# Input projection: first activation chunk and `w_in` prefetched during the preparation phase, with the weight load split by output kind

A Trainium2 kernel in raw Bass, reviewed for correctness before it was run.

## The reference

~~~python
import math
import jax, jax.numpy as jnp
from jax import lax
import numpy as np
D_MODEL = 1024
BATCH = 1
SEQ = 2048
DEPTH = 1
DEC_BATCH = 8
DEC_SEQ = 4
PAST_LEN = 8192
PAGE_SIZE = 128
HEAD_DIM = 64
D_SB = D_MODEL // 2
H_SB = D_SB // HEAD_DIM
CH_MLP = 128
D_MLP = D_MODEL - D_SB
G_MLP = D_MLP // CH_MLP
D_MIX = D_SB + D_MLP
D_IN = 3 * D_SB + 2 * D_MLP
CHUNK = 128
Q_BLOCK = 128
D_FF = 2816
CONV_W = 3
N_MOD = 6
SB_BIAS_INIT = -8.0
EPS = 1e-6
kernel_name = 'hymba_style_stickbreak_gmlp_convffn_step'
def rms_norm(x, g):
    xf = x.astype(jnp.float32)
    y = xf * lax.rsqrt(jnp.mean(xf * xf, axis=-1, keepdims=True) + EPS)
    return (y * g.astype(jnp.float32)).astype(x.dtype)
def _sb_block(q_blk, qpos_blk, k, v, k_pos, sb_bias):
    z = jnp.einsum('bqhd,bkhd->bhqk', q_blk.astype(jnp.float32), k.astype(jnp.float32)) * (HEAD_DIM ** -0.5)
    z = z + sb_bias.astype(jnp.float32)[None, :, None, None]
    mask = k_pos[None, :] < qpos_blk[:, None]
    log1m = jnp.where(mask, jax.nn.log_sigmoid(-z), 0.0)
    suffix = lax.cumsum(log1m, axis=3, reverse=True)
    between = jnp.concatenate([suffix[..., 1:], jnp.zeros_like(suffix[..., :1])], axis=-1)
    a = jnp.where(mask, jnp.exp(jax.nn.log_sigmoid(z) + between), 0.0)
    return jnp.einsum('bhqk,bkhd->bqhd', a, v.astype(jnp.float32)).astype(v.dtype)
def stick_breaking(q, k, v, q_pos, k_pos, sb_bias):
    b, tq, h, dh = q.shape
    qb = min(Q_BLOCK, tq)
    nb = -(-tq // qb)
    pad = nb * qb - tq
    qp = jnp.pad(q, ((0, 0), (0, pad), (0, 0), (0, 0)))
    pp = jnp.pad(q_pos, (0, pad))
    qs = qp.reshape(b, nb, qb, h, dh).transpose(1, 0, 2, 3, 4)
    ps = pp.reshape(nb, qb)
    out = lax.map(lambda a: _sb_block(a[0], a[1], k, v, k_pos, sb_bias), (qs, ps))
    out = out.transpose(1, 0, 2, 3, 4).reshape(b, nb * qb, h, dh)
    return out[:, :tq]
def chunk_spatial_gate(u, vn, w_s, b_s):
    b, t, g, c = u.shape
    nc = -(-t // CHUNK)
    pad = nc * CHUNK - t
    vp = jnp.pad(vn, ((0, 0), (0, pad), (0, 0), (0, 0))).reshape(b, nc, CHUNK, g, c)
    causal = jnp.tril(jnp.ones((CHUNK, CHUNK), dtype=bool))
    w = jnp.where(causal[None], w_s, 0.0)
    mixed = jnp.einsum('gts,bnsgc->bntgc', w, vp) + b_s.T[None, None, :, :, None]
    mixed = mixed.reshape(b, nc * CHUNK, g, c)[:, :t]
    return u * mixed
def decoder_layer(x, c, past_k, past_v, conv_buf, q_pos, k_pos,
                  norm1_g, norm2_g, w_ada, b_ada, w_in, q_norm_g, k_norm_g, sb_bias, v_norm_g,
                  w_s, b_s, w_out, w_up, conv_w, conv_b, w_down):
    bsz, t, _ = x.shape
    mod = (jax.nn.silu(c) @ w_ada + b_ada).reshape(bsz, N_MOD, 1, D_MODEL)
    shift1, scale1, gate1, shift2, scale2, gate2 = [mod[:, i] for i in range(N_MOD)]
    h = rms_norm(x, norm1_g) * (1 + scale1) + shift1
    proj = h @ w_in
    q, k, v, u, vg = jnp.split(proj, [D_SB, 2 * D_SB, 3 * D_SB, 3 * D_SB + D_MLP], axis=-1)
    q = rms_norm(q.reshape(bsz, t, H_SB, HEAD_DIM), q_norm_g)
    k = rms_norm(k.reshape(bsz, t, H_SB, HEAD_DIM), k_norm_g)
    v = v.reshape(bsz, t, H_SB, HEAD_DIM)
    if past_k is None:
        k_all, v_all = k, v
    else:
        k_all = jnp.concatenate([past_k.astype(k.dtype), k], axis=1)
        v_all = jnp.concatenate([past_v.astype(v.dtype), v], axis=1)
    o_sb = stick_breaking(q, k_all, v_all, q_pos, k_pos, sb_bias).reshape(bsz, t, D_SB)
    u = jax.nn.gelu(u).reshape(bsz, t, G_MLP, CH_MLP)
    vn = rms_norm(jax.nn.gelu(vg).reshape(bsz, t, G_MLP, CH_MLP), v_norm_g)
    o_mlp = chunk_spatial_gate(u, vn, w_s, b_s).reshape(bsz, t, D_MLP)
    x = x + gate1 * (jnp.concatenate([o_sb, o_mlp], axis=-1) @ w_out)
    h2 = rms_norm(x, norm2_g) * (1 + scale2) + shift2
    up = h2 @ w_up
    buf = jnp.concatenate([conv_buf.astype(up.dtype), up], axis=1)
    conv = conv_b + sum(conv_w[i] * buf[:, i:i + t] for i in range(CONV_W))
    g_ff, v_ff = jnp.split(conv, 2, axis=-1)
    x = x + gate2 * ((jax.nn.silu(g_ff) * v_ff) @ w_down)
    return x, k, v, vn, buf[:, -(CONV_W - 1):]
def setup_inputs(seed: int = 0) -> dict:
    key = jax.random.key(seed)
    ks = jax.random.split(key, 24)
    n_pages = PAST_LEN // PAGE_SIZE
    n_used = DEC_BATCH * n_pages
    n_pool = n_used + (n_used + 3) // 4
    nrm = jax.random.normal
    f32 = jnp.float32
    return {
        'x_prompt': nrm(ks[0], (BATCH, SEQ, D_MODEL), f32),
        'x_sample': nrm(ks[1], (DEC_BATCH, DEC_SEQ, D_MODEL), f32),
        'c_prompt': nrm(ks[2], (BATCH, D_MODEL), f32),
        'c_sample': nrm(ks[3], (DEC_BATCH, D_MODEL), f32),
        'cache_k': nrm(ks[4], (DEPTH, n_pool, PAGE_SIZE, H_SB, HEAD_DIM), f32),
        'cache_v': nrm(ks[5], (DEPTH, n_pool, PAGE_SIZE, H_SB, HEAD_DIM), f32),
        'state_conv': nrm(ks[6], (DEPTH, DEC_BATCH, CONV_W - 1, 2 * D_FF), f32),
        'page_table': jax.random.permutation(ks[7], n_pool)[:n_used].reshape(DEC_BATCH, n_pages).astype(jnp.int32),
        'norm1_g': 1.0 + 0.02 * nrm(ks[8], (DEPTH, D_MODEL), f32),
        'norm2_g': 1.0 + 0.02 * nrm(ks[9], (DEPTH, D_MODEL), f32),
        'w_ada': 0.5 * D_MODEL ** -0.5 * nrm(ks[10], (DEPTH, D_MODEL, N_MOD * D_MODEL), f32),
        'b_ada': 0.02 * nrm(ks[11], (DEPTH, N_MOD * D_MODEL), f32),
        'w_in': D_MODEL ** -0.5 * nrm(ks[12], (DEPTH, D_MODEL, D_IN), f32),
        'q_norm_g': 1.0 + 0.02 * nrm(ks[13], (DEPTH, HEAD_DIM), f32),
        'k_norm_g': 1.0 + 0.02 * nrm(ks[14], (DEPTH, HEAD_DIM), f32),
        'sb_bias': SB_BIAS_INIT + 0.5 * nrm(ks[23], (DEPTH, H_SB), f32),
        'v_norm_g': 1.0 + 0.02 * nrm(ks[15], (DEPTH, G_MLP, CH_MLP), f32),
        'w_s': CHUNK ** -0.5 * nrm(ks[16], (DEPTH, G_MLP, CHUNK, CHUNK), f32),
        'b_s': 1.0 + 0.1 * nrm(ks[17], (DEPTH, G_MLP, CHUNK), f32),
        'w_out': D_MIX ** -0.5 * nrm(ks[18], (DEPTH, D_MIX, D_MODEL), f32),
        'w_up': D_MODEL ** -0.5 * nrm(ks[19], (DEPTH, D_MODEL, 2 * D_FF), f32),
        'conv_w': CONV_W ** -0.5 * nrm(ks[20], (DEPTH, CONV_W, 2 * D_FF), f32),
        'conv_b': 0.02 * nrm(ks[21], (DEPTH, 2 * D_FF), f32),
        'w_down': D_FF ** -0.5 * nrm(ks[22], (DEPTH, D_FF, D_MODEL), f32),
    }
def reference(x_prompt, x_sample, c_prompt, c_sample, cache_k, cache_v, state_conv, page_table,
              norm1_g, norm2_g, w_ada, b_ada, w_in, q_norm_g, k_norm_g, sb_bias, v_norm_g,
              w_s, b_s, w_out, w_up, conv_w, conv_b, w_down):
    bp, tp, _ = x_prompt.shape
    db, ts, _ = x_sample.shape
    n_pages = page_table.shape[1]
    past_len = n_pages * PAGE_SIZE
    pos_p = jnp.arange(tp, dtype=jnp.int32)
    qpos_s = past_len + jnp.arange(ts, dtype=jnp.int32)
    kpos_s = jnp.arange(past_len + ts, dtype=jnp.int32)
    zero_buf = jnp.zeros((bp, CONV_W - 1, 2 * D_FF), x_prompt.dtype)
    yp, ys = x_prompt, x_sample
    kp_l, vp_l, ks_l, vs_l, gv_l, cp_l, cs_l = [], [], [], [], [], [], []
    for l in range(DEPTH):
        weights = (norm1_g[l], norm2_g[l], w_ada[l], b_ada[l], w_in[l], q_norm_g[l], k_norm_g[l],
                   sb_bias[l], v_norm_g[l], w_s[l], b_s[l], w_out[l], w_up[l], conv_w[l], conv_b[l],
                   w_down[l])
        yp, kp, vp, _, cbp = decoder_layer(yp, c_prompt, None, None, zero_buf, pos_p, pos_p, *weights)
        past_k = cache_k[l][page_table].reshape(db, past_len, H_SB, HEAD_DIM)
        past_v = cache_v[l][page_table].reshape(db, past_len, H_SB, HEAD_DIM)
        ys, ksn, vsn, gvs, cbs = decoder_layer(ys, c_sample, past_k, past_v, state_conv[l],
                                               qpos_s, kpos_s, *weights)
        kp_l.append(kp); vp_l.append(vp); ks_l.append(ksn); vs_l.append(vsn)
        gv_l.append(gvs); cp_l.append(cbp); cs_l.append(cbs)
    k_prompt = jnp.stack(kp_l)
    v_prompt = jnp.stack(vp_l)
    k_sample = jnp.stack(ks_l)
    v_sample = jnp.stack(vs_l)
    gmlp_v_sample = jnp.stack(gv_l)
    conv_prompt = jnp.stack(cp_l)
    conv_sample = jnp.stack(cs_l)
    return (yp, ys, k_prompt, v_prompt, k_sample, v_sample, gmlp_v_sample, conv_prompt, conv_sample)
_drawn_inputs = setup_inputs
def setup_inputs(seed=0):
    import zlib
    import numpy as np
    out = dict(_drawn_inputs(seed))
    spreads = {}
    factors = {'cache_k': 8.0,
     'cache_v': 8.0,
     'norm1_g': 2.974,
     'norm2_g': 8.318,
     'q_norm_g': 8.0,
     'k_norm_g': 7.886,
     'sb_bias': 4.58,
     'v_norm_g': 8.252,
     'b_s': 3.68,
     'conv_b': 8.0}
    for name, (base, spread) in spreads.items():
        noise = np.random.default_rng([zlib.crc32(name.encode()), seed]).standard_normal(out[name].shape)
        drawn = base * np.exp(spread * noise) if base else spread * noise
        out[name] = __import__('jax').numpy.asarray(drawn.astype(out[name].dtype))
    for name, factor in factors.items():
        out[name] = (out[name] * factor).astype(out[name].dtype)
    return out
~~~

## The kernel before

This version passed the check below.

Parts that the change does not touch are left out, as marked.

~~~python
import concourse.bass as bass
from concourse import mybir
from contextlib import ExitStack
F32 = mybir.dt.float32
BF16 = mybir.dt.bfloat16
I32 = mybir.dt.int32
ALU = mybir.AluOpType
ACT = mybir.ActivationFunctionType
AX = mybir.AxisListType
P = 128
D = 1024
KT = D // P
SEQ = 2048
NSEQ, TS = 8, 4
S = NSEQ * TS
H, HD = 8, 64
DSB = H * HD
HP = H // 2
G = 4
DIN = 3 * DSB + 2 * G * P
DFF = 2816
FT = DFF // P
NPAGE = 64
CT = 512
NCH = SEQ // CT
TT = CT // P
EPS = 1e-6
NEG = -1.0e30
QK_SCALE = HD ** -0.5
def rows(ap):
    return ap.rearrange("(r p) -> r p", p=P)
def prepare(nc, sem, a, k, w_in, w_in_loaded):
    with ExitStack() as ctx:
        def sb(name, shape, dt=F32):
            return ctx.enter_context(nc.sbuf_tensor(name, shape, dt))
        c_rows = sb("c_rows", [9, D])
        c_sig = sb("c_sig", [9, D])
        cT = sb("cT", [P, KT, 32])
        wada = sb("wada", [P, 2, 6 * D])
        vec = sb("vec", [P, 3, P])
        vecT = k["vecT"]
        ws_sb = sb("ws_sb", [P, G, P])
        mod_rows = sb("mod_rows", [P, 3, 512])
        gate_cols = sb("gate_cols", [P, 2, KT, P + S])
        pT = ctx.enter_context(nc.psum_tensor("prep_pT", [P, 2, 512], F32))
        pT2 = ctx.enter_context(nc.psum_tensor("prep_pT2", [P, 512], F32))
        pMod = ctx.enter_context(nc.psum_tensor("prep_pMod", [P, 3, 512], F32))
        pGate = ctx.enter_context(nc.psum_tensor("prep_pGate", [P, 2, 512], F32))
        small_loaded, c_loaded, c_silu = sem("small_loaded"), sem("c_loaded"), sem("c_silu")
        consts_filled, consts_made = sem("consts_filled"), sem("consts_made")
        wada_loaded = [sem("wada_loaded0"), sem("wada_loaded1")]
        tposed, tpose_read = sem("prep_transposed"), sem("prep_transpose_read")
# ... lines 53 to 55 left out
        acc, ident, wsT, wd = k["mod"], k["ident"], k["wsT"], k["wd"]
        block = ctx.enter_context(nc.Block())
        @block.sync
        def _(sp):
# ... lines 60 to 71 left out
            for kt in range(KT):
                if kt >= 2:
                    sp.wait_ge(mod_part, kt - 1)
                src = a["w_ada"][0].rearrange("(t p) n -> t p n", p=P)[kt]
                sp.dma_start(wada[:, kt % 2, :], src).then_inc(wada_loaded[kt % 2], 16)
            small(k["qg"][0:64, :], a["q_norm_g"][0].rearrange("(d a) -> d a", a=1))
            small(k["qg"][64:128, :], a["q_norm_g"][0].rearrange("(d a) -> d a", a=1))
            small(k["kg"][:], a["k_norm_g"][0:1, :].to_broadcast([P, HD]))
            small(k["vg"][:].rearrange("p g c -> p (g c)"),
                  a["v_norm_g"][0].rearrange("g (a c) -> a (g c)", a=1).to_broadcast([P, G * P]))
            small(k["bs"][:].rearrange("p g c -> p (g c)"),
                  a["b_s"][0].rearrange("g (a c) -> a (g c)", a=1).to_broadcast([P, G * P]))
            small(k["bias"][:, 0, :], a["sb_bias"][0:1, :].to_broadcast([P, H]))
            for r in range(0, P, 32):
                for t in range(TS):
                    small(k["bias_s"][r + t:r + 32:TS, 0:1], a["sb_bias"][0].rearrange("(h a) -> h a", a=1))
            small(k["pt"][:], a["page_table"].rearrange("(a b) n -> a (b n)", a=1))
            sp.wait_ge(ws_masked, 2)
            for b in range(NSEQ):
                sp.dma_start(wd[TS * b:TS * b + TS, :, TS * b:TS * b + TS], wsT[0:TS, :, 0:TS]).then_inc(wd_loaded, 16)
            sp.dma_start(w_in[:], a["w_in"][0].rearrange("(t p) n -> p t n", p=P)).then_inc(w_in_loaded, 16)
            sp.wait_ge(small_loaded, 16 * (14 + 4 * TS))
            sp.wait_ge(wd_loaded, 16 * NSEQ)
        @block.gpsimd
        def _(pool):
            pool.memset(ident[:], 0.0).then_inc(consts_filled, 1)
            pool.memset(k["mask"][:], 0.0).then_inc(consts_filled, 1)
            pool.memset(k["mask_s"][:], 0.0).then_inc(consts_filled, 1)
            pool.memset(wd[:], 0.0).then_inc(consts_filled, 1)
            pool.memset(k["eps"][:], EPS)
            pool.wait_ge(consts_filled, 4)
            pool.affine_select(out=ident[:], in_=ident[:], compare_op=ALU.not_equal, fill=1.0, base=0,
                               pattern=[[-1, P]], channel_multiplier=1).then_inc(consts_made, 1)
            pool.affine_select(out=k["mask"][:], in_=k["mask"][:], compare_op=ALU.is_gt, fill=NEG, base=0,
                               pattern=[[-1, P]], channel_multiplier=1).then_inc(consts_made, 1)
            pool.affine_select(out=k["mask_s"][:], in_=k["mask_s"][:], compare_op=ALU.is_gt, fill=NEG, base=0,
                               pattern=[[0, 32], [1, TS]], channel_multiplier=-1).then_inc(consts_made, 1)
            pool.wait_ge(consts_made, 3)
            pool.tensor_copy(k["ident_b"][:], ident[:]).then_inc(consts_made, 1)
            pool.wait_ge(tpose_read, 1 + 3 + 1)
            pool.affine_select(out=wsT[:], in_=wsT[:], compare_op=ALU.is_ge, fill=0.0, base=0,
# ... lines 113 to 203 left out
def constants(nc, ctx):
    def sb(name, shape, dt=F32):
        return ctx.enter_context(nc.sbuf_tensor("k_" + name, shape, dt))
    return {
        "ident": sb("ident", [P, P]), "ident_b": sb("ident_b", [P, P], BF16),
        "mask": sb("mask", [P, P], BF16), "mask_s": sb("mask_s", [TS, P]),
        "mod": sb("mod", [P, 48, 9]), "gain": sb("gain", [P, 2, KT, 9]),
        "vecT": sb("vecT", [P, 240]),
        "bias": sb("bias", [P, 2, H]), "bias_s": sb("bias_s", [P, 2]), "pt": sb("pt", [1, NSEQ * NPAGE], I32),
        "eps": sb("eps", [P, 1]),
        "gate_p": sb("gate_p", [P, 2, D]), "gate_s": sb("gate_s", [S, 2, D]),
    }
def input_constants(nc, ctx):
    def sb(name, shape, dt=F32):
        return ctx.enter_context(nc.sbuf_tensor("k_" + name, shape, dt))
    return {"wsT": sb("wsT", [P, G, P]), "wd": sb("wd", [S, G, S]), "qg": sb("qg", [P, 1]), "kg": sb("kg", [P, HD]),
            "vg": sb("vg", [P, G, P]), "bs": sb("bs", [P, G, P])}
def chunk_banks(nt):
    return ([("q", t) for t in range(nt)] + [("k", t) for t in range(nt)] + [("u", g) for g in range(G)]
            + [("g", t) for t in range(nt)] + [("v", t) for t in range(nt)])
def project_in(nc, sem, a, k, w, w_loaded, dr, out):
    with ExitStack() as ctx:
        def sb(name, shape, dt=F32):
            return ctx.enter_context(nc.sbuf_tensor("in_" + name, shape, dt))
        x, xn = sb("x", [P, TT, D]), sb("xn", [P, TT, D])
        hT = sb("hT", [P, KT, CT])
        sq, gsq = sb("sq", [P, DSB]), sb("gsq", [P, DSB])
        ss = sb("ss", [P, TT])
        root, rstd = sb("root", [P, TT]), sb("rstd", [P, TT])
        hss, hroot, hrstd = sb("hss", [P, H]), sb("hroot", [P, H]), sb("hrstd", [P, H])
        qn, kraw, kn = sb("qn", [P, 2, DSB]), sb("kraw", [P, DSB]), sb("kn", [P, 2, DSB])
        tq = sb("tq", [P, 2, HP, P])
        vo = sb("vo", [P, 2, DSB])
        uT = sb("uT", [P, G, CT])
        gv, gn, vn = sb("gv", [P, DSB]), sb("gn", [P, DSB]), sb("vn", [P, 2, DSB])
        mixed, om = sb("mixed", [P, G, P]), sb("om", [P, 2, G, P])
        pA = ctx.enter_context(nc.psum_tensor("in_pA", [P, 2, 512], F32))
        pT = ctx.enter_context(nc.psum_tensor("in_pT", [P, 2, 512], F32))
        pM = ctx.enter_context(nc.psum_tensor("in_pM", [P, 512], F32))
        pT2 = ctx.enter_context(nc.psum_tensor("in_pT2", [P, 512], F32))
        x_loaded = [sem(f"x_loaded{t}") for t in range(TT)]
        squared, rooted, scaled = sem("x_squared"), sem("x_rooted"), sem("rstd_ready")
        xn_ready, xT_done = sem("xn_ready"), sem("xT_done")
        hT_dve, hT_act, hT_raw = sem("hT_dve"), sem("hT_act"), sem("hT_raw")
        done = {n: sem("proj_done_" + n) for n in "qkugv"}
        read = {n: sem("proj_read_" + n) for n in "qkugv"}
        sq_ready, hss_ready, hroot_ready, hrstd_ready = sem("sq_ready"), sem("hss_ready"), sem("hroot_ready"), sem("hrstd_ready")
        gsq_ready, kraw_ready, kn_ready = sem("gsq_ready"), sem("kraw_ready"), sem("kn_ready")
        gn_ready, vn_ready = sem("gn_ready"), sem("vn_ready")
        qkT_done, qkT_read = sem("qkT_done"), sem("qkT_read")
        mix_done, mix_read, mixed_ready, om_ready = sem("mix_done"), sem("mix_read"), sem("mixed_ready"), sem("om_ready")
        tq_stored = [sem("tq_stored0"), sem("tq_stored1")]
        kn_stored = [sem("kn_stored0"), sem("kn_stored1")]
        vo_stored = [sem("vo_stored0"), sem("vo_stored1")]
        om_stored = [sem("om_stored0"), sem("om_stored1")]
        vn_stored = sem("vn_stored")
        SQ = 3 * TT
        def stat(c, kind, t, nt):
            return SQ * c + {"q": 0, "k": nt, "g": 2 * nt}[kind] + t + 1
        def banks_before(bank, nt):
            order = chunk_banks(nt)
            at = order.index(bank)
            return order[at - 2] if at >= 2 else None
        def count(c, kind, t):
            return (G if kind == "u" else TT) * c + t + 1
        block = ctx.enter_context(nc.Block())
        @block.sync
        def _(sp):
            def load_x(c, R, nt, before=None):
                for t in range(nt):
                    if before is not None:
                        sp.wait_ge(xn_ready, TT * before + t + 1)
                    if R == P:
                        src = a["x_prompt"][0].rearrange("(n p) d -> n p d", p=P)[bass.ds(TT * c + t, 1), :, :]
                        src = src.rearrange("n p d -> p (n d)")
                    else:
                        src = a["x_sample"].rearrange("b s d -> (b s) d")
                    sp.dma_start(x[0:R, t, :], src).then_inc(x_loaded[t], 16)
            def store(c, R, nt):
                pre = nt == 1
                for kind, t in chunk_banks(nt):
                    if R == P:
                        tok = bass.ds(TT * c + t, 1)
                        rows_of = lambda o: out[o][0, 0].rearrange("(n p) h e -> n p (h e)", p=P)[tok, :, :]\
                            .rearrange("n p e -> p (n e)")
                        cols_of = lambda o, r0: dr[o][r0:r0 + DSB, 0:SEQ].rearrange("(r p) (n q) -> p r n q", p=P, q=P)[:, :, tok, :]\
                            .rearrange("p r n q -> p r (n q)")
                    else:
                        rows_of = lambda o: out[o][0].rearrange("b s h e -> (b s) (h e)")
                        cols_of = lambda o, r0: dr[o][r0:r0 + DSB, SEQ:SEQ + S].rearrange("(r p) q -> p r q", p=P)
                    if kind in "qk":
                        j = (nt * (kind == "k") + t) % 2
                        if kind == "k":
                            sp.wait_ge(kn_ready, TT * c + t + 1)
                            sp.dma_start(rows_of("k_s" if pre else "k_p"), kn[0:R, t % 2, :]).then_inc(kn_stored[t % 2], 16)
                        sp.wait_ge(qkT_read, 2 * TT * c + nt * (kind == "k") + t + 2)
                        sp.dma_start(cols_of("qT" if kind == "q" else "kT", 0), tq[:, j, :, 0:R]).then_inc(tq_stored[j], 16)
                    if kind == "g":
                        if pre:
                            sp.wait_ge(vn_ready, TT * c + t + 1)
                            sp.dma_start(out["gv_s"][0].rearrange("b s g c -> (b s) (g c)"), vn[0:R, t % 2, :]).then_inc(vn_stored, 16)
                    if kind == "v":
                        sp.wait_ge(read["v"], TT * c + t + 3)
                        sp.dma_start(rows_of("v_s" if pre else "v_p"), vo[0:R, t % 2, :]).then_inc(vo_stored[t % 2], 16)
                        sp.wait_ge(om_ready, TT * c + t + 2)
                        sp.dma_start(cols_of("catT", DSB), om[:, t % 2, :, 0:R]).then_inc(om_stored[t % 2], 16)
            load_x(0, P, TT)
            with sp.Fori(0, NCH - 1) as c:
                load_x(c + 1, P, TT, c)
                store(c, P, TT)
            load_x(NCH, S, 1, NCH - 1)
            store(NCH - 1, P, TT)
            store(NCH, S, 1)
            for j in range(2):
                n = 16 * (NCH * TT // 2 + (j == 0))
                sp.wait_ge(kn_stored[j], n + 16)
                sp.wait_ge(vo_stored[j], n + 16)
                sp.wait_ge(om_stored[j], n + 16)
                sp.wait_ge(tq_stored[j], 16 * (NCH * TT + 1) + 16)
            sp.wait_ge(vn_stored, 16)
        @block.tensor
        def _(pe):
            def body(c, R, nt, W):
                order = chunk_banks(nt)
                def first_product(kt):
                    pe.wait_ge(hT_act if kt % 2 else hT_dve, KT // 2 * c + kt // 2 + 2)
                    last = pe.matmul(pA[0:R, 0, :], hT[:, kt, 0:R], w[:, kt, 0:DSB], start=kt == 0, stop=kt == KT - 1)
                    if kt == KT - 1:
                        last.then_inc(done["q"], 1)
                if R == P:
                    pe.wait_ge(read["v"], TT * c + 1)
                    for kt in range(KT):
                        pe.wait_ge(hT_act if kt % 2 else hT_dve, KT // 2 * c + kt // 2 + 1)
                        for t in range(nt):
                            if kt == 0:
                                pe.wait_ge(xn_ready, TT * c + t + 1)
                            last = pe.transpose(pT[:, kt % 2, t * P:(t + 1) * P], xn[:, t, kt * P:(kt + 1) * P], k["ident"][:])
                        last.then_inc(xT_done, 1)
                        if kt >= 2:
                            first_product(kt - 2)
                    for kt in range(KT - 2, KT):
                        first_product(kt)
                else:
                    pe.wait_ge(hT_dve, KT // 2 * c + 1)
                    pe.wait_ge(xn_ready, TT * c + 1)
                    for kt in range(KT):
                        last = pe.transpose(pT[:, 0, kt * S:(kt + 1) * S], xn[0:S, 0, kt * P:(kt + 1) * P], k["ident"][0:S, 0:S])
                    last.then_inc(xT_done, KT)
                    pe.wait_ge(hT_dve, KT // 2 * (c + 1) + 1)
                for m, (kind, t) in enumerate(order):
                    if m == 0 and R == P:
                        continue
                    before = banks_before((kind, t), nt)
                    if before:
                        pe.wait_ge(read[before[0]], count(c, *before) + 2 * (before[0] == "v"))
                    else:
                        pe.wait_ge(read["v"], TT * c + m + 1)
                    col = {"q": 0, "k": 1, "v": 2, "u": 3, "g": 4}[kind] * DSB
                    for kt in range(KT):
                        if kind == "u":
                            last = pe.matmul(pA[:, m % 2, 0:W], w[:, kt, col + t * P:col + (t + 1) * P], hT[:, kt, 0:W],
                                             start=kt == 0, stop=kt == KT - 1)
                        else:
                            last = pe.matmul(pA[0:R, m % 2, :], hT[:, kt, t * R:(t + 1) * R], w[:, kt, col:col + DSB],
                                             start=kt == 0, stop=kt == KT - 1)
                    last.then_inc(done[kind], 1)
                    if m:
                        post(c, R, nt, *order[m - 1])
            def post(c, R, nt, kind, t):
                if kind in "qk":
                    n = nt * (kind == "k") + t
                    if kind == "q":
                        pe.wait_ge(read["q"], TT * c + t + 1)
                    else:
                        pe.wait_ge(kn_ready, TT * c + t + 1)
                    src = qn if kind == "q" else kn
                    pe.wait_ge(qkT_read, 2 * TT * c + n + 1)
                    for r in range(HP):
                        last = pe.transpose(pT2[:, r * R:(r + 1) * R], src[0:R, t % 2, r * P:(r + 1) * P], k["ident"][0:R, 0:R])
                    last.then_inc(qkT_done, 1)
                if kind == "g":
                    pe.wait_ge(vn_ready, TT * c + t + 1)
                    pe.wait_ge(mix_read, TT * c + t + 1)
                    for g in range(G):
                        rhs = k["wsT"][:, g, :] if R == P else k["wd"][:, g, :]
                        last = pe.matmul(pM[:, g * R:(g + 1) * R], vn[0:R, t % 2, g * P:(g + 1) * P], rhs, start=True, stop=True)
                    last.then_inc(mix_done, 1)
            pe.wait_ge(w_loaded, 16)
            with pe.Fori(0, NCH) as c:
                body(c, P, TT, CT)
            body(NCH, S, 1, S)
        @block.scalar
        def _(act):
            act.sem_inc(read["v"], 2)
            act.sem_inc(hT_act, 1)
            act.sem_inc(qkT_read, 1)
            def square_x(c, R, nt):
                for t in range(nt):
                    act.wait_ge(x_loaded[t], 16 * c + 16)
                    act.wait_ge(xT_done, KT * c + KT)
                    act.activation(xn[0:R, t, :], x[0:R, t, :], ACT.Square, accum_out=ss[0:R, t:t + 1]).then_inc(squared, 1)
                act.wait_ge(squared, TT * c + nt)
                act.activation(root[0:R, 0:nt], ss[0:R, 0:nt], ACT.Sqrt, scale=1.0 / D, bias=k["eps"][0:R, :]).then_inc(rooted, 1)
            def body(c, R, nt, W, following=None):
                for kt in range(1, KT, 2) if R == P else ():
                        act.wait_ge(xT_done, KT * c + kt + 1 + KT)
                        if kt == 1:
                            act.wait_ge(done["v"], TT * c + TT)
# ... lines 412 to 450 left out
        def _(dve):
            dve.sem_inc(hT_dve, 1)
            def scale_x(c, R, nt):
# ... lines 454 to 456 left out
                for t in range(nt):
                    dve.tensor_scalar(xn[0:R, t, :], x[0:R, t, :], rstd[0:R, t:t + 1], None, ALU.mult).then_inc(xn_ready, 1)
            def body(c, R, nt, W, following=None):
                if R == P:
# ... lines 461 to 561 left out
KC = 512
NQ = SEQ // P
LAG = 3
RS = 6
PAIRS = 2
def attention_plan():
    steps, n = [], 0
    for pair in range(PAIRS):
        for x in range(NQ):
# ... lines 571 to 574 left out
            n += 1
    return steps
def attend_prompt(nc, sem, a, k, dr, out):
    steps = attention_plan()
    NS, NROW = len(steps), PAIRS * NQ
    TURNS = HP // PAIRS
    pair_steps = NS // PAIRS
    first_key = lambda s: steps[s][4] == (steps[s][2] + 1) * P
    with ExitStack() as ctx:
        def sb(name, shape, dt=F32):
            return ctx.enter_context(nc.sbuf_tensor("at_" + name, shape, dt))
# ... lines 586 to 592 left out
        pZ = ctx.enter_context(nc.psum_tensor("at_pZ", [P, 2, 2, KC], F32))
        pW = ctx.enter_context(nc.psum_tensor("at_pW", [P, 2, KC], F32))
        pO = ctx.enter_context(nc.psum_tensor("at_pO", [P, 2, 512], F32))
# ... lines 596 to 600 left out
        o_copied, oT_stored = sem("at_o_copied"), [sem(f"at_oT_stored{p}") for p in range(PAIRS)]
        block = ctx.enter_context(nc.Block())
        @block.sync
        def _(sp):
            def load(h, p):
                pair = lambda t: dr[t][0:DSB, 0:SEQ].rearrange("(r p) q -> r p q", p=P)[bass.ds(h, 1), :, :]
                for e in range(2):
                    r = slice(HD * e, HD * e + HD)
# ... lines 609 to 612 left out
            def store(it, p):
                sp.wait_ge(o_copied, NROW * it + NQ * (p + 1) + 2)
                dst = dr["catT"][0:DSB, 0:SEQ].rearrange("(r p) q -> r p q", p=P)[bass.ds(PAIRS * it + p, 1), :, :]
                sp.dma_start(dst.rearrange("r p q -> p (r q)"), oT[:, p, :]).then_inc(oT_stored[p], 16)
            for p in range(PAIRS):
# ... lines 618 to 707 left out
        def _(dve):
# ... lines 709 to 712 left out
            with dve.Fori(0, TURNS) as it:
                dve.wait_ge(stop_ready, NS * it + 2)
                dve.tensor_scalar(bias[:], k["bias"][:, :, bass.ds(2 * PAIRS * it, 2 * PAIRS)], 1.0, None, ALU.mult).then_inc(bias_ready, 1)
                for s in range(NS + LAG):
# ... lines 717 to 721 left out
                    if s < NS:
# ... lines 723 to 732 left out
                        for e in range(2):
                            first = 1.0 if first_key(s) else left[:, (s - 1) % RS, e, c1:c1 + 1]
                            if e:
                                dve.wait_ge(go_ready, 2 * (NS * it + s) + 2)
                            back = lambda t: t[:, r, e, c:KC][:, ::-1]
                            dve.tensor_tensor_scan(back(left), back(go), back(go), first, ALU.mult, ALU.bypass).then_inc(left_ready, 1)
        @block.gpsimd
        def _(pool):
# ... lines 741 to 749 left out
SG = NSEQ // 2
PG = 2
MSTEPS = NPAGE // PG
UNITS = PG * SG
ZC = PG * P
CHUNK_STEPS = 2 * MSTEPS // NCH
NMO = UNITS + 1
assert UNITS == PG * HP
class SampleAttention:
    def __init__(self, nc, sem, sb, pb, a, k, dr, out):
        self.a, self.k, self.dr, self.out = a, k, dr, out
        self.kpage = sb("s_kpage", [P, PG, SG, DSB])
        self.vpage = sb("s_vpage", [P, PG, SG, DSB])
        self.q = sb("s_q", [P, NSEQ, HP, 32])
        self.kT = sb("s_kT", [P, 2, SG, PG * P])
        self.go, self.stop = sb("s_go", [P, ZC]), sb("s_stop", [P, ZC])
        self.left = sb("s_left", [P, 2, ZC + 1])
        self.wT = sb("s_wT", [P, PG, P])
        self.zero = sb("s_zero", [P, DSB], BF16)
        self.o = sb("s_o", [P, HP, NSEQ, TS])
        self.pK, self.pZ, self.pO = pb("s_pK"), pb("s_pZ"), [pb("s_pO0"), pb("s_pO1")]
# ... lines 771 to 779 left out
    def new_inputs(self, sb):
        self.qraw, self.knew = sb("s_qraw", [P, HP, S]), sb("s_knew", [P, HP, S])
        self.vnew = sb("s_vnew", [TS, NSEQ, DSB])
    def step(self, c, q):
        return CHUNK_STEPS * c + q, CHUNK_STEPS // 2 * c + q // 2, q % 2
    def sp_inputs(self, sp):
        cols = lambda t: self.dr[t][0:DSB, SEQ:SEQ + S].rearrange("(r p) q -> p r q", p=P)
        sp.dma_start(self.qraw[:], cols("qT")).then_inc(self.in_loaded, 16)
        sp.dma_start(self.knew[:], cols("kT")).then_inc(self.in_loaded, 16)
# ... lines 789 to 801 left out
    def sp_store(self, sp):
        sp.wait_ge(self.o_ready, 2)
        dst = self.dr["catT"][0:DSB, SEQ:SEQ + S].rearrange("(r p) q -> p r q", p=P)
        sp.dma_start(dst, self.o[:].rearrange("p r b s -> p r (b s)")).then_inc(self.o_stored, 16)
        sp.wait_ge(self.o_stored, 16)
# ... lines 807 to 878 left out
    def kT_into(self, hp, j):
        return self.kT[:, hp % 2, :, j * P:(j + 1) * P], self.pK[:].rearrange("p (s t) -> p s t", s=SG)
    def act_piece(self, act, c, q, i):
        N, m, g = self.step(c, q)
# ... lines 883 to 941 left out
def step_pieces():
    pieces = []
    for q in range(CHUNK_STEPS):
        for i in range(NMO):
            pieces.append([(q, i)])
            if q and i in (1, 3):
                pieces[-1].append((q - 1, NMO + i // 2))
    return pieces + [[], [(CHUNK_STEPS - 1, NMO)], [], [(CHUNK_STEPS - 1, NMO + 1)]]
def attend_new_keys(nc, sa):
    with ExitStack() as ctx:
        sa.new_inputs(lambda name, shape, dt=F32: ctx.enter_context(nc.sbuf_tensor(name, shape, dt)))
        block = ctx.enter_context(nc.Block())
        @block.sync
        def _(sp):
# ... lines 956 to 965 left out
RING = 3
WO, UP, DN = 4, FT, 16
LOADS = WO + UP + DN
DF = 3
def chunk_plan(nt, pieces):
# ... lines 971 to 991 left out
    assert done == [events, len(pieces)]
    return plan
def load_of(event):
    if event[0] == "up":
        return WO + event[1]
    _, phase, n2, q, _ = event
    return WO + UP + DN // 2 * n2 + q if phase else WO // 2 * n2 + q
def load_order(plan):
    last_use, piece_at, up_end = {}, {}, 0
# ... lines 1001 to 1012 left out
    loads.append((up_end, LOADS, ("in",)))
    return [x[2] for x in sorted(loads)]
def finish_layer(nc, sem, a, k, dr, out, sa):
    assert LOADS % RING == 0
    with ExitStack() as ctx:
        sb = lambda name, shape, dt=F32: ctx.enter_context(nc.sbuf_tensor("ff_" + name, shape, dt))
# ... lines 1019 to 1021 left out
        hidden = sb("hidden", [P, FT, CT])
        xn = hidden[:, 0:8, :].rearrange("p f c -> p (f c)").rearrange("p (t d) -> p t d", t=TT)
        prod = sb("prod", [P, 2, CT])
        part = prod[:, :, 0:2 * P]
# ... lines 1026 to 1033 left out
        pB = [ctx.enter_context(nc.psum_tensor(f"ff_pB{n}", [P, 512], F32)) for n in range(4)]
        in_loaded, y_stored = sem("ff_in_loaded"), [sem(f"ff_y_stored{t}") for t in range(TT)]
        x_loaded = [sem(f"ff_x_loaded{t}") for t in range(TT)]
        w_loaded, w_used = [sem(f"ff_w_loaded{n}") for n in range(RING)], sem("ff_w_used")
        tok_done, tok_read, tok_added = sem("ff_tok_done"), sem("ff_tok_read"), sem("ff_tok_added")
        squared, rooted, scaled, xn_ready = sem("ff_squared"), sem("ff_rooted"), sem("ff_scaled"), sem("ff_xn_ready")
# ... lines 1040 to 1045 left out
        def tok(c, phase, n2, t, nt):
            return 4 * TT * c + (2 * phase + n2) * nt + t + 1
        plan_p, plan_s = chunk_plan(TT, step_pieces()), chunk_plan(1, [])
        block = ctx.enter_context(nc.Block())
        @block.sync
        def _(sp):
            def load_in(c, R, before=None):
                if before is not None:
                    sp.wait_ge(up_done, 2 * FT * (before + 1))
                src = dr["catT"].rearrange("(r p) q -> p r q", p=P)
                src = src[:, :, bass.ds(c * CT, CT)] if R == P else src[:, :, SEQ:SEQ + S]
                sp.dma_start(act_in[:, :, 0:CT if R == P else S], src).then_inc(in_loaded, 16)
# ... lines 1058 to 1070 left out
            def load_w(n, dst, src):
                sp.dma_start(dst, src).then_inc(w_loaded[n % RING], 16)
            def loads(c, order, nt=TT):
                for kind, *which in order:
# ... lines 1075 to 1121 left out
        def _(pe):
            ident = k["ident"]
            def loaded(c, n):
                per = 16 * LOADS // RING + 16 * sum(1 for q in range(WO, WO + UP) if q % RING == n % RING)
                before = sum(2 if WO <= q < WO + UP else 1 for q in range(n % RING, n + 1, RING))
                pe.wait_ge(w_loaded[n % RING], per * c + 16 * before)
            def project(c, R, nt, phase, n2, q, t):
                n = load_of(("tok", phase, n2, q, t))
# ... lines 1130 to 1149 left out
            def turn(c, R, nt):
                if R == P:
                    for kt in range(KT):
                        if kt >= 2:
                            pe.wait_ge(hT_act if kt % 2 else hT_dve, KT // 2 * c + kt // 2)
                        for t in range(nt):
                            if kt == 0:
                                pe.wait_ge(xn_ready, TT * c + t + 1)
                            last = pe.transpose(pB[kt % 2][:, t * P:(t + 1) * P], xn[:, t, kt * P:(kt + 1) * P], ident[:])
                        last.then_inc(xT_done, 1)
                    pe.wait_ge(hT_act, KT // 2 * (c + 1))
                else:
                    pe.wait_ge(xn_ready, TT * c + 1)
                    for kt in range(KT):
                        last = pe.transpose(pB[0][:, kt * S:(kt + 1) * S], xn[0:S, 0, kt * P:(kt + 1) * P], ident[0:S, 0:S])
                    last.then_inc(xT_done, KT)
                pe.wait_ge(hT_dve, KT // 2 * (c + 1))
# ... lines 1167 to 1222 left out
            for n in range(6):
                R = P if n < 5 else 64
# ... lines 1225 to 1231 left out
            for n in range(6):
                R = P if n < 5 else 64
# ... lines 1234 to 1237 left out
        def _(act):
            def load_x(c, R, nt, first=False):
                for t in range(nt):
                    if not first:
                        act.wait_ge(y_stored[t], 16 * c)
                    if R == P:
                        src = a["x_prompt"][0].rearrange("(n p) d -> n p d", p=P)[bass.ds(TT * c + t, 1), :, :].rearrange("n p d -> p (n d)")
                    else:
                        src = a["x_sample"].rearrange("b s d -> (b s) d")
                    act.dma_start(x[0:R, t, :], src).then_inc(x_loaded[t], 16)
            def square_x(c, R, nt, t):
                act.wait_ge(tok_added, tok(c, 0, 1, t, nt))
                act.activation(xn[0:R, t, :], x[0:R, t, :], ACT.Square, accum_out=ss[0:R, t:t + 1]).then_inc(squared, 1)
                act.wait_ge(squared, TT * c + t + 1)
                act.activation(root[0:R, t:t + 1], ss[0:R, t:t + 1], ACT.Sqrt, scale=1.0 / D, bias=k["eps"][0:R, :]).then_inc(rooted, 1)
# ... lines 1253 to 1286 left out
            def body(c, R, nt, W, plan):
# ... lines 1288 to 1310 left out
                for t in range(nt):
                    store_y(c, R, nt, t)
            load_x(0, P, TT, first=True)
            with act.Fori(0, NCH - 1) as c:
                body(c, P, TT, CT, plan_p)
                load_x(c + 1, P, TT)
            body(NCH - 1, P, TT, CT, plan_p)
            load_x(NCH, S, 1)
            body(NCH, S, 1, S, plan_s)
            for t in range(TT):
                act.wait_ge(y_stored[t], 16 * (NCH + (t == 0)))
        @block.vector
        def _(dve):
            def add_gated(c, R, nt, phase, n2, t):
# ... lines 1325 to 1331 left out
                if phase == 0 and n2 == 0:
                    dve.wait_ge(x_loaded[t], 16 * c + 16)
                dve.tensor_tensor(part, part, prod[0:R, slot, :], ALU.add).then_inc(tok_added, 1)
            def scale_x(c, R, t):
                dve.wait_ge(rooted, TT * c + t + 1)
                dve.reciprocal(rstd[0:R, t:t + 1], root[0:R, t:t + 1]).then_inc(scaled, 1)
                dve.wait_ge(scaled, TT * c + t + 1)
                dve.tensor_scalar(xn[0:R, t, :], x[0:R, t, :], rstd[0:R, t:t + 1], None, ALU.mult).then_inc(xn_ready, 1)
            def turned(c, R):
                if R == P:
# ... lines 1342 to 1417 left out
                    sg = raw[:, f % 2, 0, 0:W]
                    pool.tensor_tensor(sg, sg, conv[:, f % 2, 0, 0:W], ALU.mult).then_inc(silu_ready, 1)
                    pool.wait_ge(silu_ready, FT * c + f + 1)
                    pool.tensor_tensor(hidden[:, f, 0:W], sg, conv[:, f % 2, 1, 0:W], ALU.mult).then_inc(hid_ready, 1)
            with pool.Fori(0, NCH) as c:
                body(c, P, TT, CT)
            body(NCH, S, 1, S)
OUTPUTS = {
    "y_p": (1, SEQ, D), "y_s": (NSEQ, TS, D), "k_p": (1, 1, SEQ, H, HD), "v_p": (1, 1, SEQ, H, HD),
    "k_s": (1, NSEQ, TS, H, HD), "v_s": (1, NSEQ, TS, H, HD), "gv_s": (1, NSEQ, TS, G, P),
    "conv_p": (1, 1, 2, 2 * DFF), "conv_s": (1, NSEQ, 2, 2 * DFF),
}
SCRATCH = {"qT": (DSB, SEQ + S), "kT": (DSB, SEQ + S), "catT": (D, SEQ + S)}
def decoder_step(nc, a, dr, out):
    with ExitStack() as ctx:
        def sem(name):
            return ctx.enter_context(nc.semaphore(name))
        k = constants(nc, ctx)
        with ExitStack() as first:
            k1 = {**k, **input_constants(nc, first)}
            w_in, w_in_loaded = first.enter_context(nc.sbuf_tensor("w_in", [P, KT, DIN], F32)), sem("w_in_loaded")
            prepare(nc, sem, a, k1, w_in, w_in_loaded)
            project_in(nc, sem, a, k1, w_in, w_in_loaded, dr, out)
        attend_prompt(nc, sem, a, k, dr, out)
        sa = SampleAttention(nc, sem, lambda name, shape, dt=F32: ctx.enter_context(nc.sbuf_tensor(name, shape, dt)),
                             lambda name: ctx.enter_context(nc.psum_tensor(name, [P, 512], F32)), a, k, dr, out)
        attend_new_keys(nc, sa)
        finish_layer(nc, sem, a, k, dr, out, sa)
def kernel(**inputs):
    import numpy as np
    import concourse.bacc as bacc
    from concourse.bass_utils import run_bass_kernel_spmd
    nc = bacc.Bacc("TRN2", target_bir_lowering=False, num_devices=1)
    arrays, a = {}, {}
    for name, value in inputs.items():
        value = np.ascontiguousarray(value)
        arrays["in_" + name] = value
        a[name] = nc.dram_tensor("in_" + name, value.shape, mybir.dt.from_np(value.dtype), kind="ExternalInput").ap()
    out = {n: nc.dram_tensor("out_" + n, s, F32, kind="ExternalOutput").ap() for n, s in OUTPUTS.items()}
    dr = {n: nc.dram_tensor("scratch_" + n, s, F32).ap() for n, s in SCRATCH.items()}
    decoder_step(nc, a, dr, out)
    result = run_bass_kernel_spmd(nc, [arrays], core_ids=[0]).results[0]
    return tuple(result["out_" + n] for n in OUTPUTS)
~~~

## The change

The change shortens the start of the input projection. The first chunk of `x_prompt` and the whole of `w_in` are loaded at the end of `prepare`'s DMA program, into buffers made by `next_inputs` that outlive that phase. `w_in` arrives as five column blocks in the order the tensor engine uses them (q, k, u, g, v), each with its own semaphore. The first products can then start once the q block has landed, instead of waiting for all 10 MiB.

~~~diff
--- before.py
+++ after.py
@@ -26,11 +26,17 @@
 TT = CT // P
 EPS = 1e-6
 NEG = -1.0e30
 QK_SCALE = HD ** -0.5
+IN_COLUMNS = {"q": 0, "k": DSB, "u": 3 * DSB, "g": 4 * DSB, "v": 2 * DSB}
+def next_inputs(nc, sem, ctx):
+    return {"w": ctx.enter_context(nc.sbuf_tensor("in_w", [P, KT, DIN], F32)),
+            "x": ctx.enter_context(nc.sbuf_tensor("in_x", [P, TT, D], F32)),
+            "w_loaded": {kind: sem("in_w_loaded_" + kind) for kind in IN_COLUMNS},
+            "x_loaded": [sem(f"in_x_loaded{t}") for t in range(TT)]}
 def rows(ap):
     return ap.rearrange("(r p) -> r p", p=P)
-def prepare(nc, sem, a, k, w_in, w_in_loaded):
+def prepare(nc, sem, a, k, nxt):
     with ExitStack() as ctx:
         def sb(name, shape, dt=F32):
             return ctx.enter_context(nc.sbuf_tensor(name, shape, dt))
         c_rows = sb("c_rows", [9, D])
@@ -88,9 +94,13 @@
             small(k["pt"][:], a["page_table"].rearrange("(a b) n -> a (b n)", a=1))
             sp.wait_ge(ws_masked, 2)
             for b in range(NSEQ):
                 sp.dma_start(wd[TS * b:TS * b + TS, :, TS * b:TS * b + TS], wsT[0:TS, :, 0:TS]).then_inc(wd_loaded, 16)
-            sp.dma_start(w_in[:], a["w_in"][0].rearrange("(t p) n -> p t n", p=P)).then_inc(w_in_loaded, 16)
+            for t in range(TT):
+                sp.dma_start(nxt["x"][:, t, :], a["x_prompt"][0, t * P:(t + 1) * P, :]).then_inc(nxt["x_loaded"][t], 16)
+            for kind, col in IN_COLUMNS.items():
+                src = a["w_in"][0].rearrange("(t p) n -> p t n", p=P)[:, :, col:col + DSB]
+                sp.dma_start(nxt["w"][:, :, col:col + DSB], src).then_inc(nxt["w_loaded"][kind], 16)
             sp.wait_ge(small_loaded, 16 * (14 + 4 * TS))
             sp.wait_ge(wd_loaded, 16 * NSEQ)
         @block.gpsimd
         def _(pool):
@@ -220,13 +230,14 @@
             "vg": sb("vg", [P, G, P]), "bs": sb("bs", [P, G, P])}
 def chunk_banks(nt):
     return ([("q", t) for t in range(nt)] + [("k", t) for t in range(nt)] + [("u", g) for g in range(G)]
             + [("g", t) for t in range(nt)] + [("v", t) for t in range(nt)])
-def project_in(nc, sem, a, k, w, w_loaded, dr, out):
+def project_in(nc, sem, a, k, nxt, dr, out):
     with ExitStack() as ctx:
         def sb(name, shape, dt=F32):
             return ctx.enter_context(nc.sbuf_tensor("in_" + name, shape, dt))
-        x, xn = sb("x", [P, TT, D]), sb("xn", [P, TT, D])
+        w, w_loaded, x, x_loaded = nxt["w"], nxt["w_loaded"], nxt["x"], nxt["x_loaded"]
+        xn = sb("xn", [P, TT, D])
         hT = sb("hT", [P, KT, CT])
         sq, gsq = sb("sq", [P, DSB]), sb("gsq", [P, DSB])
         ss = sb("ss", [P, TT])
         root, rstd = sb("root", [P, TT]), sb("rstd", [P, TT])
@@ -240,9 +251,8 @@
         pA = ctx.enter_context(nc.psum_tensor("in_pA", [P, 2, 512], F32))
         pT = ctx.enter_context(nc.psum_tensor("in_pT", [P, 2, 512], F32))
         pM = ctx.enter_context(nc.psum_tensor("in_pM", [P, 512], F32))
         pT2 = ctx.enter_context(nc.psum_tensor("in_pT2", [P, 512], F32))
-        x_loaded = [sem(f"x_loaded{t}") for t in range(TT)]
         squared, rooted, scaled = sem("x_squared"), sem("x_rooted"), sem("rstd_ready")
         xn_ready, xT_done = sem("xn_ready"), sem("xT_done")
         hT_dve, hT_act, hT_raw = sem("hT_dve"), sem("hT_act"), sem("hT_raw")
         done = {n: sem("proj_done_" + n) for n in "qkugv"}
@@ -306,9 +316,8 @@
                         sp.wait_ge(read["v"], TT * c + t + 3)
                         sp.dma_start(rows_of("v_s" if pre else "v_p"), vo[0:R, t % 2, :]).then_inc(vo_stored[t % 2], 16)
                         sp.wait_ge(om_ready, TT * c + t + 2)
                         sp.dma_start(cols_of("catT", DSB), om[:, t % 2, :, 0:R]).then_inc(om_stored[t % 2], 16)
-            load_x(0, P, TT)
             with sp.Fori(0, NCH - 1) as c:
                 load_x(c + 1, P, TT, c)
                 store(c, P, TT)
             load_x(NCH, S, 1, NCH - 1)
@@ -329,8 +338,9 @@
                     pe.wait_ge(hT_act if kt % 2 else hT_dve, KT // 2 * c + kt // 2 + 2)
                     last = pe.matmul(pA[0:R, 0, :], hT[:, kt, 0:R], w[:, kt, 0:DSB], start=kt == 0, stop=kt == KT - 1)
                     if kt == KT - 1:
                         last.then_inc(done["q"], 1)
+                pe.wait_ge(w_loaded["q"], 16)
                 if R == P:
                     pe.wait_ge(read["v"], TT * c + 1)
                     for kt in range(KT):
                         pe.wait_ge(hT_act if kt % 2 else hT_dve, KT // 2 * c + kt // 2 + 1)
@@ -357,9 +367,11 @@
                     if before:
                         pe.wait_ge(read[before[0]], count(c, *before) + 2 * (before[0] == "v"))
                     else:
                         pe.wait_ge(read["v"], TT * c + m + 1)
-                    col = {"q": 0, "k": 1, "v": 2, "u": 3, "g": 4}[kind] * DSB
+                    if t == 0:
+                        pe.wait_ge(w_loaded[kind], 16)
+                    col = IN_COLUMNS[kind]
                     for kt in range(KT):
                         if kind == "u":
                             last = pe.matmul(pA[:, m % 2, 0:W], w[:, kt, col + t * P:col + (t + 1) * P], hT[:, kt, 0:W],
                                              start=kt == 0, stop=kt == KT - 1)
@@ -387,9 +399,8 @@
                     for g in range(G):
                         rhs = k["wsT"][:, g, :] if R == P else k["wd"][:, g, :]
                         last = pe.matmul(pM[:, g * R:(g + 1) * R], vn[0:R, t % 2, g * P:(g + 1) * P], rhs, start=True, stop=True)
                     last.then_inc(mix_done, 1)
-            pe.wait_ge(w_loaded, 16)
             with pe.Fori(0, NCH) as c:
                 body(c, P, TT, CT)
             body(NCH, S, 1, S)
         @block.scalar
@@ -1434,11 +1445,11 @@
             return ctx.enter_context(nc.semaphore(name))
         k = constants(nc, ctx)
         with ExitStack() as first:
             k1 = {**k, **input_constants(nc, first)}
-            w_in, w_in_loaded = first.enter_context(nc.sbuf_tensor("w_in", [P, KT, DIN], F32)), sem("w_in_loaded")
-            prepare(nc, sem, a, k1, w_in, w_in_loaded)
-            project_in(nc, sem, a, k1, w_in, w_in_loaded, dr, out)
+            nxt = next_inputs(nc, sem, first)
+            prepare(nc, sem, a, k1, nxt)
+            project_in(nc, sem, a, k1, nxt, dr, out)
         attend_prompt(nc, sem, a, k, dr, out)
         sa = SampleAttention(nc, sem, lambda name, shape, dt=F32: ctx.enter_context(nc.sbuf_tensor(name, shape, dt)),
                              lambda name: ctx.enter_context(nc.psum_tensor(name, [P, 512], F32)), a, k, dr, out)
         attend_new_keys(nc, sa)
~~~

## The check

The check is the build for the chip, then a run in the instruction-level simulator with its race detector on. The run must end, and the outputs must be finite and agree with the reference within bounds. The ways it can end:

A. it passes
B. a data race: two accesses to the same memory (SBUF, PSUM or DRAM) that nothing orders, a PSUM bank conflict among them
C. a semaphore race: a wait that different increments can meet, or an increment or clear that is not ordered with a wait and can change what the wait sees
D. deadlock or hang: instructions wait on each other for ever, whether the build finds the cycle, the simulator stops, or the run times out
E. NaN or inf turns up in an output or on the way
F. wrong values: finite, but they differ from the reference by more than the check allows
G. a read of memory that was never written or still holds another tile's data, or an access out of bounds
H. the build refuses the kernel: no space, an operand or instruction that the hardware rules do not allow, or a check of the builder such as low-precision accumulation
I. the chip stops the program with an error

## The review, before the run

**SBUF space.** This is the riskiest point, because `in_x` (16384 bytes per partition) now lives through `prepare`.
- `constants` come to about 23308 bytes, `input_constants` 6916, `in_w` 81920 and `in_x` 16384, for 128528 in all.
- `prepare` adds c_rows and c_sig 8192, cT 1024, wada 49152, vec 1536, ws_sb 2048, mod_rows 6144 and gate_cols 10240, or 78336.
- The peak in `prepare` is about 206864 bytes. It was about 190480 before.
- `project_in` already peaked at about 206496 bytes in the version that passed, and that figure does not change.
- The Trainium skill's SBUF page gives about 208 KiB usable, or 212992 bytes. That leaves about 6 KB, enough to pad the 29 tensors live in `prepare`. The new peak is only about 370 bytes above one that already built.

**Lifetime of the prefetched buffers.** Both are entered on `first` before `prepare` runs and released after `project_in`. No `prepare` tensor shares their bytes, and nothing uses those bytes earlier. The old code already carried the `w_in` DMA across the block boundary, so a DMA in flight there is not new.

**x, first load.** The DMA increments `nxt["x_loaded"][t]` by 16. ACT waits `act.wait_ge(x_loaded[t], 16 * c + 16)`, which is 16 at c = 0. The vector engine reads x behind the square root's statistics, as before. Exactly one load was removed (`load_x(0, P, TT)`) and one added per t, so later trips still see 32, 48 and 64. The sample load takes slot 0 to 80.

**x, reuse.** `load_x(c + 1, P, TT, c)` waits `xn_ready` at `TT * before + t + 1`. That follows the vector read, which follows ACT's square, which follows the earlier load. The overwrite and the second increment of the same semaphore are therefore both ordered.

**w, per kind.** The wait `pe.wait_ge(w_loaded["q"], 16)` at the head of `body` covers `first_product` and the skipped m == 0. Every other kind meets `if t == 0: pe.wait_ge(w_loaded[kind], 16)` at its first bank, and t for u is the group index, which also starts at 0. Later t of a kind follow in PE program order. Each semaphore has a single increment of 16 and is never cleared, so the constant wait inside `Fori` passes on every later trip and in the sample body.

**Concurrent write and read inside w.** PE reads q columns while the k to v blocks are still landing. The blocks `w[:, :, col:col + DSB]` are disjoint in bytes but interleave across kt, so a detector using bounding ranges would object. The passing version already has interleaved accesses in flight together: the strided `bias_s` loads, and the `cols_of` stores into scratch columns. Exact comparison is therefore likely.

**Column map.** The old map was {q 0, k 1, v 2, u 3, g 4} × DSB. `IN_COLUMNS` gives 0, 512, 1024 for v, 1536 for u and 2048 for g. They are identical, they cover all of DIN = 2560, and the load and the general loop read the same table.

**Shapes.** `x_prompt[0, t * P:(t + 1) * P, :]` is [128, 1024] into `x[:, t, :]`. Each w block is [128, 8, 512] on both sides, in 2 KiB runs, 1024 per block. That is far below any descriptor limit.

**Deadlock.** All nine DMAs are issued before SP's last waits in `prepare`, and no wait on them lies ahead of their issue. SP's projection program now begins at chunk 1's load, which depends only on chunk 0's work.

**Names and semaphores.** `in_x` is no longer allocated in `project_in`, and `in_w` matches no input name. The net cost is four semaphores. A rough count of the whole kernel is about 150, though several declarations are out of view.

**PSUM and numerics.** The banks, accumulation flags and products are unchanged.

**Least trust.** The SBUF peak in `prepare` deserves the least trust, followed by the interleaved column blocks under the race detector.

Chances: A 90%, B 3%, C 1%, D 1%, E 0.5%, F 1%, G 0.5%, H 2.5%, I 0.5%.

Forecast: A

## The result

The version passed the check.

## Why

**SBUF space.** Counting the tensors printed, `in_w` is 81920 bytes per partition and `in_x` 16384. With `constants` (23308) and `input_constants` (6916) that makes 128528. `prepare` adds 78336, so its peak rises from 190480 to 206864. The Trainium skill's SBUF page gives about 208 KiB usable, 212992 bytes, and the build accepted the layout. `project_in` keeps its total of 206496, because `x` moved out of it and `in_x` came in. One more tensor of 8 KiB held through `prepare` would exceed the page's figure (not run).

**The first load of x.** The change adds one DMA per `t` in `prepare` and removes `load_x(0, P, TT)`. ACT waits `act.wait_ge(x_loaded[t], 16 * c + 16)`, so the values for chunks 0 to 3 are 16, 32, 48 and 64, and 80 for the sample rows in slot 0. Had the old load stayed, two transfers would have written the same bytes with nothing between them, and chunk 1's wait at 32 could have been met by the duplicate (not run).

**Reuse of x.** `load_x(c + 1, P, TT, c)` still waits `sp.wait_ge(xn_ready, TT * before + t + 1)`. That increment comes from the vector multiply reading `x`, which follows ACT's square and so the earlier load. At most one load per semaphore is in flight.

**The five blocks of w.** For prompt chunks the products of q's first bank (t = 0) are issued by `first_product`, and the general loop skips that bank with `if m == 0 and R == P:`; the other q banks run in that loop with t above 0. The wait under `if t == 0:` would therefore guard no q product of a prompt chunk; `pe.wait_ge(w_loaded["q"], 16)` at the head of `body` does. Without it, PE would read columns whose load nothing had ordered before the read (not run). Every other kind reaches `if t == 0:` at its first bank, and later `t` follow in PE's program order.

**One semaphore per block.** Each has one transfer and one increment of 16, so 16 means that block has landed. With one shared semaphore, a wait for 16 could have been filled by increments from several transfers: the skill's DMA page warns of that. The semaphores are never cleared, so a constant wait inside `Fori` also holds on later trips.

**The column table.** `IN_COLUMNS` lists the kinds in issue order, but each offset is the old one: v stays at `2 * DSB` though it is loaded last. Source, destination and the general loop all read the same table; `first_product` keeps the literal `0:DSB`, which is q's offset in it. Numbering offsets by position in the dictionary would have swapped v, u and g at use and given wrong values (not run).

**Lifetime.** Both tensors are entered on `first`, before `prepare` and until `project_in` ends, so transfers in flight across the block boundary land in bytes no other tensor holds. The earlier version already carried `w_in` across in the same way.

**Not settled.** The blocks interleave in each partition while PE may already be reading another block. The pass shows no report from the race detector; it does not show whether such accesses overlapped in time or how the detector compares strided ranges. No timing is shown either, so the intended saving is not confirmed.

## On a chip

The code waits for the full 16 of each transfer before reading its bytes, and the skill's DMA page says that the full count means all data has landed, so the new ordering should carry over to a chip. No chip run is shown, and neither is any measurement that the q block arrives early enough to shorten the start.

## The review in hindsight

The review was right. What decided it was working each new risk out with numbers: the SBUF peak of 206864 against 212992, the `x_loaded` values 16 to 80 against `16 * c + 16`, and the observation that the wait at the head of `body` covers `first_product` and the skipped m == 0, which is the easiest guard to lose in this change.

Its column check compared the old map with `IN_COLUMNS` offset by offset rather than trusting the dictionary order.

Two points rested on less. The count of about 150 semaphores is an estimate that the printed lines do not let a reader check; the firm part is the net addition of four. The conclusion that the detector compares strided accesses exactly was argued from the version that passed, and the result agrees with it without proving it. The review named that place as doubtful and weighted it low, which was fair.

## What to carry to other kernels

When one load is split into blocks so that work can start early, give each block its own semaphore and find the first reader of each block, including readers on a special path that skips the general loop. When a first load is hoisted into an earlier phase, check that the old load is gone and count the semaphore again over every trip and the tail. Add up the memory live in the earlier phase, since that is where the longer lifetime costs space.
